# Third q/k weight unit brought into the opening interleave of modulation and projection; modulation turns moved to banks 6 and 7

A Trainium2 kernel in raw Bass, reviewed for correctness before it was run.

## The reference

~~~python
import math, functools
import jax, jax.numpy as jnp
from jax import lax
import numpy as np
D_MODEL = 1024
BATCH = 1
SEQ = 1024
DEPTH = 1
DEC_BATCH = 8
DEC_SEQ = 4
PAST_LEN = 2048
PAGE_SIZE = 128
N_HEADS = 8
HEAD_DIM = 64
ATT_WIDTH = N_HEADS * HEAD_DIM
CONV_GROUPS = 8
CONV_GROUP_CH = 64
CONV_CH = CONV_GROUPS * CONV_GROUP_CH
CONV_WIDTH = 3
D_FF = 4 * D_MODEL
Q_BLOCK = 128
EPS = 1e-6
N_MOD = 6
SB_SCALE = 1.0 / math.sqrt(HEAD_DIM)
SB_BIAS_INIT = -8.0
IN_SPLITS = (ATT_WIDTH,) * 3 + (CONV_CH,) * 3 + (D_MODEL,) * 2
IN_WIDTH = sum(IN_SPLITS)
IN_OFFSETS = np.cumsum(IN_SPLITS)[:-1].tolist()
kernel_name = "stickbreak_shortconv_gated_hybrid_step"
def rms_norm(x, g):
    x32 = x.astype(jnp.float32)
    y = x32 * lax.rsqrt(jnp.mean(x32 * x32, axis=-1, keepdims=True) + EPS)
    return (y * g.astype(jnp.float32)).astype(x.dtype)
def ada_mod(c, w_ada, b_ada):
    m = jax.nn.silu(c) @ w_ada + b_ada
    return [t[:, None, :] for t in jnp.split(m, N_MOD, axis=-1)]
def project_in(h, w_in, q_norm_g, k_norm_g):
    b, t, _ = h.shape
    parts = jnp.split(h @ w_in, IN_OFFSETS, axis=-1)
    q = rms_norm(parts[0].reshape(b, t, N_HEADS, HEAD_DIM), q_norm_g)
    k = rms_norm(parts[1].reshape(b, t, N_HEADS, HEAD_DIM), k_norm_g)
    v = parts[2].reshape(b, t, N_HEADS, HEAD_DIM)
    return q, k, v, parts[3], parts[4], parts[5], parts[6], parts[7]
def stick_breaking(z, valid):
    log_beta = jax.nn.log_sigmoid(z)
    log_keep = jnp.where(valid, jax.nn.log_sigmoid(-z), 0.0)
    suffix = lax.cumsum(log_keep, axis=z.ndim - 1, reverse=True) - log_keep
    return jnp.where(valid, jnp.exp(log_beta + suffix), 0.0)
def sb_logits(q, k, sb_bias):
    z = jnp.einsum('bqhd,bkhd->bhqk', q, k).astype(jnp.float32) * SB_SCALE
    return z + sb_bias.astype(jnp.float32)[None, :, None, None]
def sb_attention_prompt(q, k, v, sb_bias):
    b, t, h, d = q.shape
    key_pos = jnp.arange(t)
    def block(i):
        start = i * Q_BLOCK
        qb = lax.dynamic_slice_in_dim(q, start, Q_BLOCK, axis=1)
        z = sb_logits(qb, k, sb_bias)
        q_pos = start + jnp.arange(Q_BLOCK)
        valid = key_pos[None, :] < q_pos[:, None]
        a = stick_breaking(z, valid).astype(v.dtype)
        return jnp.einsum('bhqk,bkhd->bqhd', a, v)
    o = lax.map(block, jnp.arange(t // Q_BLOCK))
    return jnp.moveaxis(o, 0, 1).reshape(b, t, h, d)
def sb_attention_sample(q, k_new, v_new, sb_bias, k_past, v_past):
    p = k_past.shape[1]
    t = q.shape[1]
    z = jnp.concatenate([sb_logits(q, k_past, sb_bias), sb_logits(q, k_new, sb_bias)], axis=-1)
    key_pos = jnp.arange(p + t)
    q_pos = p + jnp.arange(t)
    valid = key_pos[None, :] < q_pos[:, None]
    a = stick_breaking(z, valid).astype(v_new.dtype)
    return (jnp.einsum('bhqk,bkhd->bqhd', a[..., :p], v_past)
            + jnp.einsum('bhqk,bkhd->bqhd', a[..., p:], v_new))
def short_conv(u, prev, w, bias):
    t = u.shape[1]
    win = jnp.concatenate([prev.astype(u.dtype), u], axis=1)
    y = bias + sum(w[j] * win[:, j:j + t] for j in range(CONV_WIDTH))
    return y, win[:, -(CONV_WIDTH - 1):]
def merge_branches(o_att, y_conv, ga, gb, w_att_out, w_conv_out, w_o):
    b, t = y_conv.shape[:2]
    ya = o_att.reshape(b, t, ATT_WIDTH) @ w_att_out
    yb = y_conv @ w_conv_out
    return (jax.nn.sigmoid(ga) * ya + jax.nn.sigmoid(gb) * yb) @ w_o
def sqrelu_mlp(h, w1, w2):
    return jnp.square(jax.nn.relu(h @ w1)) @ w2
def decoder_layer(x, c, attend, conv_prev, rms_g1, rms_g2, w_ada, b_ada, w_in, q_norm_g, k_norm_g, sb_bias,
                  conv_w, conv_b, w_att_out, w_conv_out, w_o, w_mlp1, w_mlp2):
    sh1, sc1, gt1, sh2, sc2, gt2 = ada_mod(c, w_ada, b_ada)
    h = rms_norm(x, rms_g1) * (1 + sc1) + sh1
    q, k, v, hc, bgate, cgate, ga, gb = project_in(h, w_in, q_norm_g, k_norm_g)
    o_att = attend(q, k, v, sb_bias)
    yc, conv_state = short_conv(cgate * hc, conv_prev, conv_w, conv_b)
    x = x + gt1 * merge_branches(o_att, bgate * yc, ga, gb, w_att_out, w_conv_out, w_o)
    h2 = rms_norm(x, rms_g2) * (1 + sc2) + sh2
    x = x + gt2 * sqrelu_mlp(h2, w_mlp1, w_mlp2)
    return x, k, v, conv_state
def setup_inputs(seed: int = 0) -> dict:
    key = jax.random.key(seed)
    ks = jax.random.split(key, 24)
    n_pages = PAST_LEN // PAGE_SIZE
    n_used = DEC_BATCH * n_pages
    n_phys = n_used + max(1, n_used // 4)
    f32 = jnp.float32
    nrm = lambda k, s, scale: jax.random.normal(k, s, f32) * scale
    page_table = jax.random.permutation(ks[7], n_phys)[:n_used].reshape(DEC_BATCH, n_pages).astype(jnp.int32)
    return {
        "x_prompt": nrm(ks[0], (BATCH, SEQ, D_MODEL), 1.0),
        "x_sample": nrm(ks[1], (DEC_BATCH, DEC_SEQ, D_MODEL), 1.0),
        "c_prompt": nrm(ks[2], (BATCH, D_MODEL), 1.0),
        "c_sample": nrm(ks[3], (DEC_BATCH, D_MODEL), 1.0),
        "cache_k": nrm(ks[4], (DEPTH, n_phys, PAGE_SIZE, N_HEADS, HEAD_DIM), 1.0),
        "cache_v": nrm(ks[5], (DEPTH, n_phys, PAGE_SIZE, N_HEADS, HEAD_DIM), 1.0),
        "state_conv": nrm(ks[6], (DEPTH, DEC_BATCH, CONV_WIDTH - 1, CONV_CH), 1.0),
        "page_table": page_table,
        "rms_g1": 1.0 + nrm(ks[8], (DEPTH, D_MODEL), 0.02),
        "rms_g2": 1.0 + nrm(ks[9], (DEPTH, D_MODEL), 0.02),
        "w_ada": nrm(ks[10], (DEPTH, D_MODEL, N_MOD * D_MODEL), 0.2 * D_MODEL ** -0.5),
        "b_ada": nrm(ks[11], (DEPTH, N_MOD * D_MODEL), 0.01),
        "w_in": nrm(ks[12], (DEPTH, D_MODEL, IN_WIDTH), D_MODEL ** -0.5),
        "q_norm_g": 1.0 + nrm(ks[13], (DEPTH, HEAD_DIM), 0.02),
        "k_norm_g": 1.0 + nrm(ks[14], (DEPTH, HEAD_DIM), 0.02),
        "sb_bias": SB_BIAS_INIT + nrm(ks[22], (DEPTH, N_HEADS), 0.1),
        "conv_w": nrm(ks[15], (DEPTH, CONV_WIDTH, CONV_CH), CONV_WIDTH ** -0.5),
        "conv_b": nrm(ks[16], (DEPTH, CONV_CH), 0.01),
        "w_att_out": nrm(ks[17], (DEPTH, ATT_WIDTH, D_MODEL), ATT_WIDTH ** -0.5),
        "w_conv_out": nrm(ks[18], (DEPTH, CONV_CH, D_MODEL), CONV_CH ** -0.5),
        "w_o": nrm(ks[19], (DEPTH, D_MODEL, D_MODEL), D_MODEL ** -0.5),
        "w_mlp1": nrm(ks[20], (DEPTH, D_MODEL, D_FF), D_MODEL ** -0.5),
        "w_mlp2": nrm(ks[21], (DEPTH, D_FF, D_MODEL), D_FF ** -0.5),
    }
def reference(x_prompt, x_sample, c_prompt, c_sample, cache_k, cache_v, state_conv, page_table,
              rms_g1, rms_g2, w_ada, b_ada, w_in, q_norm_g, k_norm_g, sb_bias, conv_w, conv_b,
              w_att_out, w_conv_out, w_o, w_mlp1, w_mlp2):
    yp, ys = x_prompt, x_sample
    bp, bs = x_prompt.shape[0], x_sample.shape[0]
    kp_l, vp_l, cp_l, ks_l, vs_l, cs_l = [], [], [], [], [], []
    for l in range(DEPTH):
        lw = (rms_g1[l], rms_g2[l], w_ada[l], b_ada[l], w_in[l], q_norm_g[l], k_norm_g[l], sb_bias[l],
              conv_w[l], conv_b[l], w_att_out[l], w_conv_out[l], w_o[l], w_mlp1[l], w_mlp2[l])
        conv0 = jnp.zeros((bp, CONV_WIDTH - 1, CONV_CH), yp.dtype)
        yp, kp, vp, cp = decoder_layer(yp, c_prompt, sb_attention_prompt, conv0, *lw)
        k_past = cache_k[l][page_table].reshape(bs, -1, N_HEADS, HEAD_DIM)
        v_past = cache_v[l][page_table].reshape(bs, -1, N_HEADS, HEAD_DIM)
        attend = functools.partial(sb_attention_sample, k_past=k_past, v_past=v_past)
        ys, kn, vn, cn = decoder_layer(ys, c_sample, attend, state_conv[l], *lw)
        kp_l.append(kp); vp_l.append(vp); cp_l.append(cp)
        ks_l.append(kn); vs_l.append(vn); cs_l.append(cn)
    return (yp, ys, jnp.stack(kp_l), jnp.stack(vp_l), jnp.stack(cp_l),
            jnp.stack(ks_l), jnp.stack(vs_l), jnp.stack(cs_l))
_drawn_inputs = setup_inputs
def setup_inputs(seed=0):
    import zlib
    import numpy as np
    out = dict(_drawn_inputs(seed))
    spreads = {}
    factors = {'cache_k': 8.0,
     'cache_v': 8.0,
     'rms_g2': 8.0,
     'b_ada': 2.856,
     'q_norm_g': 8.0,
     'k_norm_g': 2.93,
     'sb_bias': 8.0,
     'conv_b': 64.0,
     'w_att_out': 8.0,
     'state_conv': 5.905}
    for name, (base, spread) in spreads.items():
        noise = np.random.default_rng([zlib.crc32(name.encode()), seed]).standard_normal(out[name].shape)
        drawn = base * np.exp(spread * noise) if base else spread * noise
        out[name] = __import__('jax').numpy.asarray(drawn.astype(out[name].dtype))
    for name, factor in factors.items():
        out[name] = (out[name] * factor).astype(out[name].dtype)
    return out
~~~

## The kernel before

This version passed the check below.

Parts that the change does not touch are left out, as marked.

~~~python
from contextlib import ExitStack
from collections import namedtuple
import numpy as np
import concourse.bass as bass
from concourse import mybir
F32 = mybir.dt.float32
F32R = mybir.dt.float32r
I32 = mybir.dt.int32
ALU = mybir.AluOpType
ACT = mybir.ActivationFunctionType
ds = bass.ds
P = 128
D = 1024
SEQ = 1024
DEC_B = 8
DEC_T = 4
NS = DEC_B * DEC_T
T = SEQ + NS
NCH = 3
CH = T // NCH
LASTP = SEQ - 2 * CH
HD = 64
NH = 8
NPAIR = NH // 2
ATT = NH * HD
CONV = 512
CB = CONV // P
FF = 4096
DB = D // P
PAGES = 16
PAGE = 128
NPHYS = 160
EPS = 1e-6
NMOD = 6
PAIRS = FF // 256
HALF = T // 2
SUB = T // 4
GRP = 4
SCALE = 1.0 / float(np.sqrt(HD))
SMALL = {}
# ... lines 41 to 45 left out
N_SMALL = _at
TABLES = {}
# ... lines 48 to 52 left out
N_TABLES = _at
W_ADA, W_IN, W_MERGE, W_WO, W_M1, W_M2 = 0, 48, 88, 96, 104, 136
N_UNITS = 168
Group = namedtuple("Group", "kind u c bank eng at before")
def by_chunks(blocks):
    return [(b, c) for c in range(NCH) for b in blocks]
def by_blocks(blocks):
    return [(b, c) for b in blocks for c in range(NCH)]
MERGE_BLOCKS = (7, 0, 1, 2, 3, 4, 5, 6)
MERGE_ORDER = by_blocks(range(6)) + by_chunks((6, 7))
WO_ORDER = by_chunks((0, 1)) + by_blocks(range(2, 6)) + by_chunks((6, 7))
ADD_NTH, SQ_NTH, SUM_NTH = {}, {}, {}
# ... lines 65 to 71 left out
SQ_USERS = list(SQ_NTH)
PLAIN = 2
Product = namedtuple("Product", "weights tokens eng")
PRODUCTS = (Product("A11", "B11", "a"), Product("A12", "B21", "d"), Product("S2", "T2", "d"), Product("S1", "T1", "a"),
# ... lines 76 to 82 left out
class Plan:
# ... lines 84 to 122 left out
        n = len(self.groups)
        both = banks if kind == "s" else (banks[(n - self.base) % len(banks)],)
        before = sorted({self.held[x] for x in both if x in self.held})
        self.groups.append(Group(kind, u, c, both[0], eng, self.counts[eng] + 1, before))
        self.counts[eng] += 1
        for x in both:
            self.held[x] = (eng, self.counts[eng])
        for x in u if isinstance(u, tuple) else (u,):
            self.end[x] = n + 1
    def start(self, name):
        self.base = len(self.groups)
        self.phase[name] = (self.base, dict(self.counts))
    def build(self):
        self.start("qk")
        a6 = (0, 1, 2, 3, 4, 5)
        for u, c in by_blocks((0, 1)):
            if c < 2:
                self.add("qk", u, c, "d", a6)
        for u in (0, 1):
            self.add("qk", u, 2, "d", a6)
        for u, c in by_blocks(range(2, 8)):
            self.add("qk", u, c, "d", a6)
        self.start("v")
        for t in range(9):
            self.add("v", (8, 9, 10, 11), t, "a", a6)
        self.start("mix")
        for i in range(12):
            for c in range(NCH):
                self.add(("hc", "C", "B")[i % 3], 12 + i, c, "add"[i % 3], (0, 1))
        for i in range(16):
            for c in range(NCH):
                self.add("gate", 24 + i, c, "a", (0, 1))
        b5 = (0, 1, 2, 3, 4)
        self.start("merge")
        for b, c in MERGE_ORDER:
            self.add("ya", self.merge0 + b, c, "d", b5)
# ... lines 159 to 171 left out
            elif kind == "m1":
                for j, product in enumerate(PRODUCTS):
                    at += at % 2
                    self.add("s", (), (p, j), product.eng, (at % 8, at % 8 + 1))
                    at += 2
                    self.half_end[self.half_at["s", p, j]] = len(self.groups)
            else:
                for d in range(DB):
                    for c in range(NCH):
                        self.add("m2", self.m2_unit[p, d // 4], (p, d, c), "d", (at % 8,))
                        at += 1
                    self.half_end[self.half_at["m2", p, d // 4, d // 2 % 2]] = len(self.groups)
    def half_free(self, i):
        return self.half_end[i - 4] if i >= 4 else self.end[self.mlp0 - 2 + i // 2]
    def free_at(self, u):
        before = u - 6 if u in (12, 13) else u - 2
        return self.end[before] if before >= 0 else 0
PLAN = Plan()
GROUPS = PLAN.groups
GROUP_OF = {(x.kind, *x.c): n for n, x in enumerate(GROUPS) if x.kind in ("m1", "s", "m2")}
HALVES = PLAN.halves
BY_ACT = [*range(14, 42)]
def plain_unit(i):
    return HALVES[i].what in (0, 1) and HALVES[i].u in [PLAN.m1_unit[p, q] for p in range(PLAIN) for q in (0, 1)]
def splits_of(u):
    if u < PLAN.mlp0:
        return u + 1
    return PLAN.mlp0 + max(i + 1 for i, x in enumerate(HALVES) if x.u == u)
def tiles_before(p):
    return 6 * min(p, PLAIN) + 4 * max(p - PLAIN, 0)
Tile = namedtuple("Tile", "n block half at")
TILES = {1: Tile(0, 0, 0, 1), 4: Tile(1, 1, 1, 2), 5: Tile(2, 0, 1, 1), 6: Tile(3, 1, 0, 0)}
T_AT = {GROUP_OF["m1", 0, 0, 0] + 3 + n: n for n in range(9)}
T_AT.update({GROUP_OF["m2", 0, d, 2]: n for d, n in ((0, 9), (2, 10), (4, 11), (6, 12))})
T_AT.update({GROUP_OF["s", PLAIN, 0]: 13, GROUP_OF["s", PLAIN, 3]: 14})
T_HIGH = {g: {2: 0, 4: 1, 8: 2, 13: 3}[n] for g, n in T_AT.items() if n in (2, 4, 8, 13)}
Step = namedtuple("Step", "p i c n final")
STEPS = []
# ... lines 210 to 214 left out
NSTEP = len(STEPS)
ITEMS = [(g, j) for g in (0, 1) for j in range(-1, PAGES)]
NITEM = len(ITEMS)
TICKS = 51
MIX0 = PLAN.phase["mix"][0]
DENSE_A, DENSE_B, ITEM_AT, TURN_AT, ADA_AT, ADA_TURN_AT = {}, {}, {}, {}, {}, {}
# ... lines 221 to 244 left out
SLOTS = ("scores", "dense_a", "sturn", "sscore", "turn", "dense_b", "ada", "sav", "av")
def place(k, what):
    return k * len(SLOTS) + SLOTS.index(what)
PLACE_OF_GROUP = {}
# ... lines 249 to 259 left out
RAW = raw_order()
RAW_OF = {x: i for i, x in enumerate(RAW)}
NRAW = 3
ADA_FIRST = [m for b in range(DB) for m in (b, DB + b)]
ADA_ORDER = ADA_FIRST + [m for kind, m in RAW if kind == "ada"]
ADA_NTH = {m: i for i, m in enumerate(ADA_ORDER)}
# ... lines 266 to 273 left out
KV = kv_order()
KV_OF = {x[:2]: i for i, x in enumerate(KV)}
NKV = 3
# ... lines 277 to 291 left out
def program(nc, a):
    ctx = ExitStack()
    with ctx:
# ... lines 295 to 326 left out
        W = here[0]
# ... lines 328 to 338 left out
        AT = [inw(f"AT{s}", [P, 512], F32) for s in (0, 1)]
# ... lines 340 to 343 left out
        ring_at = top[0]
        ring = [inw(f"ring{s}", [P, GRP, 512], F32) for s in range(NKV)]
        gt_at = top[0]
        gt = [inw(f"gt{s}", [P, T], F32) for s in (0, 1)]
        up_at = top[0]
        up = inw("up", [P, SEQ + 2], F32)
        us = inw("us", [P, DEC_B, 6], F32)
        osel = inw("osel", [P, ATT], F32)
        xt = inw("xt", [P, DB, T], F32, at=W)
        wvH = inw("wvH", [P, DB, ATT], F32R, at=sets_at)
        wvL = inw("wvL", [P, DB, ATT], F32R, at=ring_at + 8192)
        rst = inw("rst", [P, T], F32, at=up_at)
        hs = inw("hs", [P, DB, NS], F32, at=gt_at)
        pair = [inw(f"pair{s}", [P, 2, P], F32, at=gt_at + 1024 * (s + 1)) for s in (0, 1)]
        sqx = [put(f"sqx{b}", [P, T], F32, at=hid0 + 4 * T * (DB + b)) for b in range(DB)]
        pre_at = [act8_at + 4 * T * b for b in range(DB)] + [at_at, at_at + 4096] + [ring_at + 4096 * b for b in range(6)]
        pre = [put(f"pre{n}", [P, 1024], F32, at=at) for n, at in enumerate(pre_at)]
        qsq = [inw(f"qsq{s}", [P, CH], F32, at=at_at + 1408 * s) for s in (0, 1)]
        qrs = [inw(f"qrs{s}", [P, CH], F32, at=at_at + 1408 * (2 + s)) for s in (0, 1)]
        qsqH = inw("qsqH", [P, 2, CH], F32R, at=gt_at)
        qsqL = inw("qsqL", [P, 2, CH], F32R, at=gt_at + 8 * CH)
        oyH = inw("oyH", [P, DB, T], F32R, at=W)
        oyL = inw("oyL", [P, DB, T], F32R, at=W + 4 * DB * T)
        h2H = inw("h2H", [P, DB, T], F32R, at=W)
        h2L = inw("h2L", [P, DB, T], F32R, at=W + 4 * DB * T)
        top[0] = W + 8 * DB * T
        hid_at = (hid0 + 24 * T * 2, top[0])
        sc = [inw(f"sc{s}", [P, CH], F32) for s in range(3)]
        sq = [inw(f"sq{s}", [P, CH], F32) for s in (0, 1)]
        rst2 = inw("rst2", [P, T], F32)
        hs2 = inw("hs2", [P, DB, NS], F32)
        top[0] = hid_at[1] + 16 * T
        smp = [inw(f"smp{s}", [P, NS], F32) for s in (0, 1)]
# ... lines 377 to 395 left out
        psum = ctx.enter_context(nc.psum_tensor("psum", [P, 8, 512], F32))
        bank = [psum[:, b, :] for b in range(8)]
        sz_ps, ada_ps, st_ps, o_ps = bank[2][:, 0:P], bank[3][:, 0:P], bank[4][:, 0:P], bank[6][:, 0:P]
        O_ps, g_ps = bank[7], bank[7][:, 0:64]
        def sm(name, lo=0, hi=None):
            b, e = SMALL[name]
            return small[:, b + lo:e if hi is None else b + hi]
# ... lines 403 to 406 left out
        gate_dram = nc.dram_tensor("gate_scratch", (16, P, T), F32).ap()
        yc_dram = nc.dram_tensor("yc_scratch", (CB, P, T), F32).ap()
        S = {n: ctx.enter_context(nc.semaphore(n)) for n in """
# ... lines 410 to 424 left out
        QK_N = 24
# ... lines 426 to 448 left out
        def _(sp):
            sp.dma_start(small[:, :], a["small"]).then_inc(S["small_in"], 16)
            def load_raw(i):
                kind, n = RAW[i]
                if i >= NRAW:
                    before, m = RAW[i - NRAW]
                    if before == "dense":
                        sp.wait_ge(S["split"], splits_of(m))
                    else:
                        sp.wait_ge(S["ada_done"], ADA_NTH[m] + 1)
                unit = PLAN.where[n] if kind == "dense" else W_ADA + n
                sp.dma_start(raw[i % NRAW][:, :], a["weights"][unit]).then_inc(S[f"raw_in{i % NRAW}"], 16)
            def load_kv(i):
                kind, m, _ = KV[i]
                g, j = ITEMS[m]
                if i >= NKV:
                    before, mm, _ = KV[i - NKV]
                    sp.wait_ge(S["s_z"] if before == "k" else S["s_av"], mm + 1)
                elif i > 0:
                    sp.wait_ge(S["dense_done"], MIX0)
                else:
                    sp.wait_ge(S["ada_done"], 16)
                    sp.wait_ge(S["tables_in"], 32)
                cols = (g * PAGES + j) * GRP
                numbers = nc.values_load_multi_w_load_instructions(
                    pages[0:1, cols:cols + GRP], engines=(mybir.EngineType.SP,), min_val=0, max_val=NPHYS - 1)[1]
                cache = a["cache_k"] if kind == "k" else a["cache_v"]
                for s, page in enumerate(numbers):
                    sp.dma_start(ring[i % NKV][:, s, :], cache[page, :, :]).then_inc(S[f"kv_in{i % NKV}"], 16)
            for b in range(DB):
                sp.dma_start(xt[:, b, :], a["xT"][:, b, :]).then_inc(S[f"x_in{b}"], 16)
            order = load_order()
            load_raw(0)
            load_raw(1)
            for n, m in enumerate(ADA_FIRST):
                sp.dma_start(pre[n][:, :], a["weights"][W_ADA + m]).then_inc(S[f"ada_in{n}"], 16)
            sp.dma_start(tables[:, :], a["tables"]).then_inc(S["tables_in"], 16)
            sp.dma_start(pages[:, :], a["pages"]).then_inc(S["tables_in"], 16)
            for i in range(2, RAW_OF["dense", 14]):
                load_raw(i)
            for _, which, i in order:
                if which:
                    load_kv(i)
                else:
                    load_raw(i)
            done = max(i for _, which, i in order if not which) + 1
            sp.wait_ge(S["z_done"], 2 * NSTEP)
            sp.wait_ge(S["s_z"], NITEM)
            sp.wait_ge(S["kout"], 16 * NPAIR)
            sp.wait_ge(S["spill1"], 16 * CB)
            for b in range(CB):
                sp.dma_start(act8[:, NPAIR + b, :], yc_dram[b]).then_inc(S["yc_in"], 16)
            def load_gates(x):
                if x < 5:
# ... lines 503 to 540 left out
        def _(pool):
            steps = [0]
            def mark(inst):
                inst.then_inc(S["pool_step"], 1)
                steps[0] += 1
            mark(pool.memset(zero[:, :], 0.0))
            mark(pool.memset(eps[:, :], EPS))
            mark(pool.memset(ones[:, :], 1.0))
            mark(pool.memset(cT[:, :, :], 0.0))
            pool.wait_ge(S["pool_step"], steps[0])
            pool.sem_inc(S["consts"], 1)
            def split(u):
                i = RAW_OF["dense", u]
                free = PLAN.free_at(u)
# ... lines 555 to 560 left out
                else:
                    mark(pool.tensor_tensor(wh[u % 2][:, :], src[:, :], zero[:, 0:1].to_broadcast([P, 1024]), ALU.add))
                    pool.wait_ge(S["pool_step"], steps[0])
                pool.tensor_tensor(wl[u % 2][:, :], src[:, :], wh[u % 2][:, :].bitcast(F32), ALU.subtract)\
                    .then_inc(S["split"], 1)
            def split_v(u):
                i = RAW_OF["dense", u]
                n = slice((u - 8) * P, (u - 7) * P)
                pool.wait_ge(S["h_lo"], 2 * DB)
                pool.wait_ge(S["h_sample"], 1)
                pool.wait_ge(S[f"raw_in{i % NRAW}"], 16 * (i // NRAW + 1))
                src = raw[i % NRAW][:, :].rearrange("p (k n) -> p k n", k=DB)
                mark(pool.tensor_tensor(wvH[:, :, n], src, zero[:, 0:1].unsqueeze(2).to_broadcast([P, DB, P]), ALU.add))
                pool.wait_ge(S["pool_step"], steps[0])
                pool.tensor_tensor(wvL[:, :, n], src, wvH[:, :, n].bitcast(F32), ALU.subtract).then_inc(S["split"], 1)
            for u in range(2, 8):
                split(u)
            for u in range(8, 12):
                split_v(u)
            def weights_a(k):
                st = STEPS[k]
                for h in (0, 1):
                    x = 2 * k + h
                    b = beta[x % 4]
                    pool.wait_ge(S["scan_done"], x + 1)
                    pool.tensor_tensor(b[:, 1:st.n + 1], b[:, 1:st.n + 1], kb[x % 4][:, 0:st.n], ALU.mult)\
                        .then_inc(S["a_done"], 1)
            def sample_a(m):
                n = NS if ITEMS[m][1] < 0 else PAGE
                b = sbeta[m % 2]
                pool.wait_ge(S["s_scan"], m + 1)
# ... lines 592 to 606 left out
            def weight_sums(p):
# ... lines 608 to 613 left out
                if p > PLAIN:
                    pool.wait_ge(S["split"], PLAN.mlp0 + PLAN.half_at["s", p - 1, 4] + 1)
                else:
                    pool.wait_ge(S["hid_lo"], tiles_before(PLAIN))
                mark(pool.tensor_tensor(s3[:, :], a11, a21, ALU.subtract))
                pool.wait_ge(S["pool_step"], steps[0])
                mark(pool.tensor_tensor(a21, a21, a22, ALU.add))
                pool.wait_ge(S["pool_step"], steps[0])
                pool.wait_ge(S["split"], PLAN.mlp0 + first + 2)
                mark(pool.tensor_tensor(a11, a21, a11, ALU.subtract))
                pool.wait_ge(S["pool_step"], steps[0])
                pool.tensor_tensor(a12, a12, a11, ALU.subtract).then_inc(S["weight_sums"], 1)
                pool.wait_ge(S["weight_sums"], p - PLAIN + 1)
            for i, half in enumerate(HALVES):
                if half.what == "S2":
                    weight_sums(half.pair)
                if plain_unit(i):
                    if half.what == 0:
                        pool.wait_ge(S["split_high"], len(BY_ACT) + i + 2)
                        x, xl = wh[i // 2 % 2][:, :], wl[i // 2 % 2][:, :]
                        pool.tensor_tensor(xl, source_of(i, 1024), x.bitcast(F32), ALU.subtract).then_inc(S["split"], 2)
                    continue
                pool.wait_ge(S["split_high"], len(BY_ACT) + i + 1)
                x, xl = place_of(i)
                pool.tensor_tensor(xl, source_of(i), x.bitcast(F32), ALU.subtract).then_inc(S["split"], 1)
        @block.tensor
        def _(pe):
            pe.wait_ge(S["consts"], 1)
            def release(g):
                for eng, at in GROUPS[g].before:
                    pe.wait_ge(S["bank_dve"] if eng == "d" else S["bank_act"], at)
            def three(out, triples, within=None, ready=None):
                n, end = 0, 3 * len(triples) - 1
                for xh, xl, yh, yl in triples:
                    if ready:
                        ready(n // 3)
                    for x, y in ((xh, yh), (xl, yh), (xh, yl)):
                        mm = pe.matmul(out, x, y, start=n == 0, stop=n == end)
                        n += 1
                    if within:
                        within(n // 3 - 1)
                return mm
            def wcols(u, kt, lo=0, width=P):
                at = kt * width + lo
                return wh[u % 2][:, at:at + P], wl[u % 2][:, at:at + P]
            def dense(g, src_h, src_l, kts=range(DB), within=None):
                u, c = GROUPS[g].u, GROUPS[g].c
                pe.wait_ge(S["split"], u + 1)
                release(g)
                three(bank[GROUPS[g].bank][:, 0:CH],
                      [(*wcols(u, kt), src_h[:, kt, chunk(c)], src_l[:, kt, chunk(c)]) for kt in kts], within)\
                    .then_inc(S["dense_done"], 1)
            def ada(m, out):
                n = ADA_NTH[m]
                if n < 16:
                    pe.wait_ge(S[f"ada_in{n}"], 16)
                    src = pre[n]
                else:
                    i = RAW_OF["ada", m]
                    pe.wait_ge(S[f"raw_in{i % NRAW}"], 16 * (i // NRAW + 1))
                    src = raw[i % NRAW]
                for kt in range(DB):
                    at = 32 * (kt % 4)
                    mm = pe.matmul(out[at:at + 32, :], cT[:, kt, :], src[:, kt * P:(kt + 1) * P],
                                   start=kt < 4, stop=kt >= 4, tile_position=(0, at))
                mm.then_inc(S["ada_done"], 1)
            for b in range(0, DB, 2):
                pe.wait_ge(S["squares_added"], b // 2 + 1)
                for c in range(NCH):
                    mm = pe.matmul(bank[c][:, 0:CH], ones[:, :], sqx[b][:, chunk(c)], start=b == 0, stop=b == DB - 2)
                    if b == DB - 2:
                        mm.then_inc(S["rms_done"], 1)
            pe.wait_ge(S["c_ready"], 1)
            def first_units(kt, groups):
                pe.wait_ge(S["h_lo"], 2 * kt + 1)
                for g in groups:
                    u, c = GROUPS[g].u, GROUPS[g].c
                    out = bank[GROUPS[g].bank][:, 0:CH]
                    x, xl = wcols(u, kt)
                    pe.matmul(out, x, hH[:, kt, chunk(c)], start=kt == 0, stop=False)
                    pe.matmul(out, xl, hH[:, kt, chunk(c)], start=False, stop=False)
                    mm = pe.matmul(out, x, hL[:, kt, chunk(c)], start=False, stop=kt == DB - 1)
                    if kt == DB - 1:
                        mm.then_inc(S["dense_done"], 1)
            for kt in range(DB + 2):
                if kt == 2:
                    pe.wait_ge(S["split"], 2)
                    pe.wait_ge(S["rstd"], NCH)
                if kt >= 2:
                    first_units(kt - 2, (0, 1))
                if kt < DB:
                    if kt >= 2:
                        pe.wait_ge(S["ada_copied"], kt - 1)
                    for x, m in enumerate((kt, DB + kt)):
                        ada(m, bank[6 + kt % 2][:, P * x:P * x + P])
                if kt >= 2:
                    first_units(kt - 2, (2, 3))
                if kt < DB:
                    pe.wait_ge(S["ada_copied"], kt + 1)
                    if kt >= 2:
                        pe.wait_ge(S["mods_done"], 2 * kt - 2)
                    for x in (0, 1):
                        mm = pe.matmul(bank[4 + kt % 2][:, 16 * x:16 * x + 9], pair[kt % 2][:, x, :], sm("sel9"), start=True, stop=True)
                    mm.then_inc(S["ada_turned"], 1)
            pe.wait_ge(S["h_sample"], 1)
            pe.wait_ge(S["mods_done"], 16)
            def head_sums(g):
                pe.wait_ge(S["qk_sq_lo"], g + 1)
                if g >= 2:
                    pe.wait_ge(S["qk_rs"], g - 1)
                pe.matmul(bank[6 + g % 2][:, 0:CH], head_r[:, :], qsqH[:, g % 2, :], start=True, stop=False)
                pe.matmul(bank[6 + g % 2][:, 0:CH], head_r[:, :], qsqL[:, g % 2, :], start=False, stop=True)\
                    .then_inc(S["qk_sum"], 1)
            for g in range(4, QK_N):
                dense(g, hH, hL)
                if g == 6:
                    pe.wait_ge(S["head_ready"], 1)
                if g >= 6:
                    head_sums(g - 6)
            pe.wait_ge(S["split"], 12)
            for t in range(9):
                g = V0 + t
                rows = P if t < 8 else NS
                release(g)
                three(bank[GROUPS[g].bank][0:rows, :],
                      [(hH[:, kt, t * P:t * P + rows], hL[:, kt, t * P:t * P + rows], wvH[:, kt, :], wvL[:, kt, :])
                       for kt in range(DB)]).then_inc(S["dense_done"], 1)
                if t < 6:
                    head_sums(QK_N - 6 + t)
            pe.wait_ge(S["qk_ready"], QK_N)
            pe.wait_ge(S["bank_dve"], evictions("mix", "d"))
            pe.wait_ge(S["bank_act"], evictions("mix", "a"))
            def scores(k):
                st = STEPS[k]
                for h in (0, 1):
# ... lines 749 to 753 left out
                    if h == 1 and k - 1 in ADA_AT:
                        pe.wait_ge(S["ada_copied"], ADA_NTH[ADA_AT[k - 1]] - 7)
                    if h == 1 and k - 1 in ADA_TURN_AT:
                        pe.wait_ge(S["mods_done"], ADA_NTH[ADA_TURN_AT[k - 1]] + 1)
                    at = P * st.i + 512 * st.c
                    pe.matmul(bank[2 + h][:, 0:st.n], act8[half, st.p, P * st.i:P * st.i + P],
                              act8[half, NPAIR + st.p, at:at + st.n], start=True, stop=True).then_inc(S["z_done"], 1)
            def turn(k):
                st = STEPS[k]
                for h in (0, 1):
# ... lines 764 to 769 left out
                    for j in range(st.n // P):
                        mm = pe.transpose(bank[4 + h][:, j * P:(j + 1) * P], beta[x % 4][:, 1 + j * P:1 + (j + 1) * P], ident)
                    mm.then_inc(S["at_done"], 1)
            def values(k):
                st = STEPS[k]
# ... lines 775 to 778 left out
                for j in range(st.n // P):
                    for h in (0, 1):
# ... lines 781 to 783 left out
                        if j == st.n // P - 1:
                            mm.then_inc(S["av_done"], 1)
            def ada_turn(m, out):
                n = ADA_NTH[m]
                pe.wait_ge(S["ada_copied"], n - 7)
                pe.matmul(out[:, 0:9], ada_y[n % 2][:, :], sm("sel9"), start=True, stop=True).then_inc(S["ada_turned"], 1)
            def sample_scores(m, k):
                g, j = ITEMS[m]
# ... lines 792 to 800 left out
                for p in range(NPAIR):
                    for s in range(GRP):
                        keys = act8[:, NPAIR + p, samp] if j < 0 else ring[i % NKV][:, s, p * P:(p + 1) * P]
                        mm = pe.matmul(sz_ps[32 * s:32 * s + 32, 0:n], qb[:, GRP * g + s, 32 * p:32 * p + 32], keys,
                                       start=p == 0, stop=p == NPAIR - 1, tile_position=(0, 32 * s))
                mm.then_inc(S["s_z"], 1)
            def sample_turn(m, k):
                n = NS if ITEMS[m][1] < 0 else PAGE
# ... lines 809 to 814 left out
            def sample_values(m):
                g, j = ITEMS[m]
                pe.wait_ge(S["s_at"], m + 1)
                if j < 0:
                    if g:
                        pe.wait_ge(S["s_o"], g)
                    pe.matmul(O_ps[:, :], sAT[m % 2][0:NS, :], vsb[0:NS, 8, :], start=True, stop=False).then_inc(S["s_av"], 1)
                    return
                i = KV_OF["v", m]
                pe.wait_ge(S[f"kv_in{i % NKV}"], 64 * (i // NKV + 1))
                for s in range(GRP):
                    mm = pe.matmul(O_ps[32 * s:32 * s + 32, :], sAT[m % 2][:, 32 * s:32 * s + 32], ring[i % NKV][:, s, :],
                                   start=False, stop=j == PAGES - 1, tile_position=(0, 32 * s))
                mm.then_inc(S["s_av"], 1)
            def gather(g):
                pe.wait_ge(S["s_osel"], g + 1)
                if g:
                    pe.wait_ge(S["s_o"], g)
                for p in range(NPAIR):
                    mm = pe.matmul(g_ps[:, 16 * p:16 * p + 16], osel[:, p * P:(p + 1) * P], tb("selG"), start=True, stop=True)
                mm.then_inc(S["s_g"], 1)
            for k in range(TICKS):
                if k < NSTEP:
# ... lines 838 to 851 left out
                if k in ADA_AT:
                    pe.wait_ge(S["mods_done"], ADA_NTH[ADA_AT[k]])
                    pe.wait_ge(S["beta_done"], min(2 * k + 2, 2 * NSTEP))
                    ada(ADA_AT[k], ada_ps)
# ... lines 856 to 885 left out
            def split_done(i):
                pe.wait_ge(S["split"], PLAN.mlp0 + i + 1)
            def m1(g):
                p, q, c = GROUPS[g].c
# ... lines 890 to 904 left out
            def winograd(g):
# ... lines 906 to 912 left out
                for t in (0, 1):
                    cols = slice(SUB * t, SUB * t + SUB)
                    mm = three(bank[GROUPS[g].bank + t][:, 0:SUB],
                               [(w[:, kt * P:kt * P + P], wlow[:, kt * P:kt * P + P], y[:, kt, cols], yl[:, kt, cols]) for kt in range(4)])
                mm.then_inc(S["dense_done"], 1)
            def m2(g):
                p, d, c = GROUPS[g].c
# ... lines 920 to 936 left out
        def _(act):
# ... lines 938 to 941 left out
            def own():
                act.wait_ge(S["act_step"], steps[0])
            act.preload_act_table_set("sigmoid_and_others")
            act.wait_ge(S["small_in"], 16)
            act.wait_ge(S["consts"], 1)
            act.activation(cT[:, :, 0:9], sm("cT").rearrange("p (k c) -> p k c", k=DB), ACT.Sigmoid).then_inc(S["csig"], 1)
            act.preload_act_table_set("natural_log_exp_and_others")
            for b in range(DB):
                act.wait_ge(S[f"x_in{b}"], 16)
                act.activation(sqx[b][:, :], xt[:, b, :], ACT.Square).then_inc(S["squares"], 1)
            def first_inverse(c):
                act.wait_ge(S["rms_done"], c + 1)
                mark(act.activation(rst[:, chunk(c)], bank[c][:, 0:CH], ACT.Ln, scale=1.0 / D, bias=eps[:, :]))
                own()
                act.activation(rst[:, chunk(c)], rst[:, chunk(c)], ACT.Exp, scale=-0.5).then_inc(S["rstd"], 1)
            def pair_copy(b):
                act.wait_ge(S["ada_done"], 2 * b + 2)
                if b >= 2:
                    act.wait_ge(S["ada_turned"], b - 1)
                act.activation(pair[b % 2][:, :, :].rearrange("p a n -> p (a n)"), bank[6 + b % 2][:, 0:2 * P], ACT.Copy)\
                    .then_inc(S["ada_copied"], 1)
            def first_modulations(b):
                act.wait_ge(S["ada_turned"], b + 1)
                turned = bank[4 + b % 2]
                act.activation(mods[:, DB + b, :], turned[:, 16:25], ACT.Identity, scale=sm("g1", b, b + 1), bias=gain1[:, b:b + 1])\
                    .then_inc(S["mods_done"], 1)
                act.activation(mods[:, b, :], turned[:, 0:9], ACT.Identity, bias=sm("b_ada", b, b + 1)).then_inc(S["mods_done"], 1)
            def first_hi(b, x):
                cols = first_cols[x]
                act.wait_ge(S["scaled"], 2 * b + x + 1)
                act.activation(hH[:, b, cols], xt[:, b, cols], ACT.Identity, bias=mods[:, b, 0:1]).then_inc(S["h_hi"], 1)
            first_inverse(0)
            first_inverse(1)
            pair_copy(0)
            first_inverse(2)
            act.wait_ge(S["gain_ready"], 1)
            for b in range(DB):
                first_modulations(b)
                act.wait_ge(S["mods_done"], 2 * b + 2)
                first_hi(b, 0)
                if b + 1 < DB:
# ... lines 983 to 1018 left out
            act.preload_act_table_set("sigmoid_and_others")
            act.wait_ge(S["qk_ready"], QK_N)
            for p in range(NPAIR):
                act.dma_start(a["kT"][:, p, :], act8[:, NPAIR + p, :]).then_inc(S["kout"], 16)
# ... lines 1023 to 1025 left out
            def probability(k):
                st = STEPS[k]
                for h in (0, 1):
# ... lines 1029 to 1032 left out
                    act.activation(beta[x % 4][:, 1:st.n + 1], bank[2 + h][:, 0:st.n], ACT.Sigmoid,
                                   bias=sm("bias8", 2 * st.p + h, 2 * st.p + h + 1), scale=SCALE).then_inc(S["beta_done"], 1)
            def turned(k):
                n = STEPS[k].n
                act.wait_ge(S["at_done"], 2 * k + 2)
# ... lines 1038 to 1049 left out
            def split_high(g):
                if g + 1 in ends:
# ... lines 1052 to 1054 left out
                    act.wait_ge(S[f"raw_in{i % NRAW}"], 16 * (i // NRAW + 1))
                    act.activation(wh[u % 2][:, :], raw[i % NRAW][:, :], ACT.Copy).then_inc(S["split_high"], 1)
            def convolve_first(cb, g):
                w, bias = sm("conv_w", cb, cb + 1), sm("conv_b", cb, cb + 1)
# ... lines 1059 to 1156 left out
            def half_high(g):
                for i in freed.get(g, ()):
# ... lines 1159 to 1167 left out
                    if x.what in ("S1", "S2", "S3", "S4"):
                        act.wait_ge(S["weight_sums"], x.pair - PLAIN + 1)
                    else:
                        act.wait_ge(S[f"raw_in{j % NRAW}"], 16 * (j // NRAW + 1))
# ... lines 1172 to 1225 left out
        def _(dve):
# ... lines 1227 to 1231 left out
            def own():
                dve.wait_ge(S["dve_step"], steps[0])
            def f(t):
                return t.bitcast(F32)
# ... lines 1236 to 1240 left out
            dve.wait_ge(S["csig"], 1)
            tt(cT[:, :, 0:9], sm("cT").rearrange("p (k c) -> p k c", k=DB), cT[:, :, 0:9], ALU.mult).then_inc(S["c_ready"], 1)
            stt(gain1[:, :], sm("b_ada", 8, 16), 1.0, sm("g1"), ALU.add, ALU.mult).then_inc(S["gain_ready"], 1)
            mark(ts(b1[:, :], sm("b_ada", 32, 40), 1.0, None, ALU.add))
            own()
# ... lines 1246 to 1248 left out
            for u in (0, 1):
                dve.wait_ge(S[f"raw_in{u}"], 16)
                mark(cp(wh[u][:, :], raw[u][:, :]))
                own()
                tt(wl[u][:, :], raw[u][:, :], f(wh[u][:, :]), ALU.subtract).then_inc(S["split"], 1)
            def ada_copy(m, ps):
                n = ADA_NTH[m]
                dve.wait_ge(S["ada_done"], n + 1)
                dve.wait_ge(S["ada_turned"], max(n - 9, 8))
                cp(ada_y[n % 2][:, :], ps).then_inc(S["ada_copied"], 1)
            def modulation(m, ps):
                dve.wait_ge(S["ada_turned"], ADA_NTH[m] - 7)
                if 32 <= m < 40:
                    ts(mods[:, m, :], ps, b1[:, m - 32:m - 31], sm("g2", m - 32, m - 31), ALU.add, ALU.mult)\
                        .then_inc(S["mods_done"], 1)
                else:
                    ts(mods[:, m, :], ps, sm("b_ada", m, m + 1), None, ALU.add).then_inc(S["mods_done"], 1)
            def first_lo(b):
                dve.wait_ge(S["mods_done"], 2 * b + 2)
                for x, cols in enumerate(first_cols):
                    dve.wait_ge(S["h_hi"], 2 * b + x + 1)
# ... lines 1270 to 1272 left out
            for b in range(DB):
                dve.wait_ge(S["mods_done"], 2 * b + 1)
                for cols in first_cols:
                    stt(xt[:, b, cols], xt[:, b, cols], mods[:, DB + b, 0:1], rst[:, cols], ALU.mult, ALU.mult)\
# ... lines 1277 to 1286 left out
            dve.wait_ge(S["h_hi"], 2 * DB + 1)
            tt(hL[:, :, samp], hs[:, :, :], f(hH[:, :, samp]), ALU.subtract).then_inc(S["h_sample"], 1)
            def qk_block(g):
                return act8[:, GROUPS[g].u // 2 + NPAIR * (GROUPS[g].u % 2), chunk(GROUPS[g].c)]
            def normalise(g):
                dve.wait_ge(S["qk_rs"], g + 1)
                x = qk_block(g)
                stt(x, x, sm("gk" if GROUPS[g].u % 2 else "gq"), qrs[g % 2][:, :], ALU.mult, ALU.mult).then_inc(S["qk_ready"], 1)
            def low_square(g):
                dve.wait_ge(S["qk_sq_hi"], g + 1)
                tt(qsqL[:, g % 2, :], qsq[g % 2][:, :], f(qsqH[:, g % 2, :]), ALU.subtract).then_inc(S["qk_sq_lo"], 1)
            dve.wait_ge(S["tables_in"], 32)
            cp(head_r[:, :], tb("headones")).then_inc(S["head_ready"], 1)
# ... lines 1300 to 1309 left out
            dve.wait_ge(S["tables_in"], 32)
            dve.wait_ge(S["qk_ready"], QK_N)
            dve.wait_ge(S["dense_done"], MIX0)
            mark(dve.memset(qb[:, :, :], 0.0))
# ... lines 1314 to 1695 left out
OUTS = {
# ... lines 1697 to 1707 left out
def lay(x):
# ... lines 1709 to 1720 left out
    fill("gq", np.tile(x["q_norm_g"][0], 2)[:, None])
    fill("gk", np.tile(x["k_norm_g"][0], 2)[:, None])
    fill("bias8", np.broadcast_to(x["sb_bias"][0], (P, NH)))
    fill("biasrow", np.tile(np.repeat(x["sb_bias"][0], DEC_T), GRP)[:, None])
# ... lines 1725 to 1765 left out
def kernel(**inputs):
# ... lines 1767 to 1770 left out
    for name, arr in lay({n: np.asarray(v) for n, v in inputs.items()}).items():
        arrays["in_" + name] = arr
        aps[name] = nc.dram_tensor("in_" + name, arr.shape, mybir.dt.from_np(arr.dtype), kind="ExternalInput").ap()
    for name, shape in (("yT", (P, DB, T)), ("kT", (P, NPAIR, T)), ("v", (T, ATT)), ("tail", (P, CB, 18))):
        aps[name] = nc.dram_tensor("out_" + name, shape, F32, kind="ExternalOutput").ap()
# ... lines 1776 to 1779 left out
~~~

## The change

The opening phase interleaves the first modulation products with the q/k projection of units 0 and 1. This change adds unit 2 to that interleave, so that six groups fill banks 0 to 5 while the modulations arrive. Unit 2's split weights go into two buffers laid over the first two modulation weight tiles, which are free after two modulation products, and its raw load moves forward in the queue. The small turned modulations move into spare columns of banks 6 and 7, and the order of the third-chunk groups and the reuse of the weight buffers follow the new schedule.

~~~diff
--- before.py
+++ after.py
@@ -134,14 +134,14 @@
         self.phase[name] = (self.base, dict(self.counts))
     def build(self):
         self.start("qk")
         a6 = (0, 1, 2, 3, 4, 5)
-        for u, c in by_blocks((0, 1)):
+        for u, c in by_blocks((0, 1, 2)):
             if c < 2:
                 self.add("qk", u, c, "d", a6)
-        for u in (0, 1):
+        for u in (1, 0, 2):
             self.add("qk", u, 2, "d", a6)
-        for u, c in by_blocks(range(2, 8)):
+        for u, c in by_blocks(range(3, 8)):
             self.add("qk", u, c, "d", a6)
         self.start("v")
         for t in range(9):
             self.add("v", (8, 9, 10, 11), t, "a", a6)
@@ -183,9 +183,9 @@
                     self.half_end[self.half_at["m2", p, d // 4, d // 2 % 2]] = len(self.groups)
     def half_free(self, i):
         return self.half_end[i - 4] if i >= 4 else self.end[self.mlp0 - 2 + i // 2]
     def free_at(self, u):
-        before = u - 6 if u in (12, 13) else u - 2
+        before = u - 6 if u in (12, 13) else 0 if u == 4 else u - 2
         return self.end[before] if before >= 0 else 0
 PLAN = Plan()
 GROUPS = PLAN.groups
 GROUP_OF = {(x.kind, *x.c): n for n, x in enumerate(GROUPS) if x.kind in ("m1", "s", "m2")}
@@ -355,10 +355,11 @@
         rst = inw("rst", [P, T], F32, at=up_at)
         hs = inw("hs", [P, DB, NS], F32, at=gt_at)
         pair = [inw(f"pair{s}", [P, 2, P], F32, at=gt_at + 1024 * (s + 1)) for s in (0, 1)]
         sqx = [put(f"sqx{b}", [P, T], F32, at=hid0 + 4 * T * (DB + b)) for b in range(DB)]
-        pre_at = [act8_at + 4 * T * b for b in range(DB)] + [at_at, at_at + 4096] + [ring_at + 4096 * b for b in range(6)]
+        pre_at = [act8_at + 4 * T * b for b in (7, 6, 0, 1, 2, 3, 4, 5)] + [at_at, at_at + 4096] + [ring_at + 4096 * b for b in range(6)]
         pre = [put(f"pre{n}", [P, 1024], F32, at=at) for n, at in enumerate(pre_at)]
+        wxH, wxL = put("wxH", [P, 1024], F32R, at=pre_at[0]), put("wxL", [P, 1024], F32R, at=pre_at[1])
         qsq = [inw(f"qsq{s}", [P, CH], F32, at=at_at + 1408 * s) for s in (0, 1)]
         qrs = [inw(f"qrs{s}", [P, CH], F32, at=at_at + 1408 * (2 + s)) for s in (0, 1)]
         qsqH = inw("qsqH", [P, 2, CH], F32R, at=gt_at)
         qsqL = inw("qsqL", [P, 2, CH], F32R, at=gt_at + 8 * CH)
@@ -481,11 +482,13 @@
             load_raw(0)
             load_raw(1)
             for n, m in enumerate(ADA_FIRST):
                 sp.dma_start(pre[n][:, :], a["weights"][W_ADA + m]).then_inc(S[f"ada_in{n}"], 16)
+                if n == 1:
+                    load_raw(2)
             sp.dma_start(tables[:, :], a["tables"]).then_inc(S["tables_in"], 16)
             sp.dma_start(pages[:, :], a["pages"]).then_inc(S["tables_in"], 16)
-            for i in range(2, RAW_OF["dense", 14]):
+            for i in range(3, RAW_OF["dense", 14]):
                 load_raw(i)
             for _, which, i in order:
                 if which:
                     load_kv(i)
@@ -572,9 +575,14 @@
                 src = raw[i % NRAW][:, :].rearrange("p (k n) -> p k n", k=DB)
                 mark(pool.tensor_tensor(wvH[:, :, n], src, zero[:, 0:1].unsqueeze(2).to_broadcast([P, DB, P]), ALU.add))
                 pool.wait_ge(S["pool_step"], steps[0])
                 pool.tensor_tensor(wvL[:, :, n], src, wvH[:, :, n].bitcast(F32), ALU.subtract).then_inc(S["split"], 1)
-            for u in range(2, 8):
+            pool.wait_ge(S["ada_done"], 2)
+            pool.wait_ge(S["raw_in2"], 16)
+            mark(pool.tensor_tensor(wxH[:, :], raw[2][:, :], zero[:, 0:1].to_broadcast([P, 1024]), ALU.add))
+            pool.wait_ge(S["pool_step"], steps[0])
+            pool.tensor_tensor(wxL[:, :], raw[2][:, :], wxH[:, :].bitcast(F32), ALU.subtract).then_inc(S["split"], 1)
+            for u in range(3, 8):
                 split(u)
             for u in range(8, 12):
                 split_v(u)
             def weights_a(k):
@@ -654,8 +662,10 @@
                         within(n // 3 - 1)
                 return mm
             def wcols(u, kt, lo=0, width=P):
                 at = kt * width + lo
+                if u == 2:
+                    return wxH[:, at:at + P], wxL[:, at:at + P]
                 return wh[u % 2][:, at:at + P], wl[u % 2][:, at:at + P]
             def dense(g, src_h, src_l, kts=range(DB), within=None):
                 u, c = GROUPS[g].u, GROUPS[g].c
                 pe.wait_ge(S["split"], u + 1)
@@ -696,25 +706,23 @@
                     if kt == DB - 1:
                         mm.then_inc(S["dense_done"], 1)
             for kt in range(DB + 2):
                 if kt == 2:
-                    pe.wait_ge(S["split"], 2)
+                    pe.wait_ge(S["split"], 3)
                     pe.wait_ge(S["rstd"], NCH)
                 if kt >= 2:
-                    first_units(kt - 2, (0, 1))
+                    first_units(kt - 2, (0, 1, 2))
                 if kt < DB:
                     if kt >= 2:
-                        pe.wait_ge(S["ada_copied"], kt - 1)
+                        pe.wait_ge(S["mods_done"], 2 * kt - 2)
                     for x, m in enumerate((kt, DB + kt)):
                         ada(m, bank[6 + kt % 2][:, P * x:P * x + P])
                 if kt >= 2:
-                    first_units(kt - 2, (2, 3))
+                    first_units(kt - 2, (3, 4, 5))
                 if kt < DB:
                     pe.wait_ge(S["ada_copied"], kt + 1)
-                    if kt >= 2:
-                        pe.wait_ge(S["mods_done"], 2 * kt - 2)
                     for x in (0, 1):
-                        mm = pe.matmul(bank[4 + kt % 2][:, 16 * x:16 * x + 9], pair[kt % 2][:, x, :], sm("sel9"), start=True, stop=True)
+                        mm = pe.matmul(bank[6 + kt % 2][:, 256 + 16 * x:256 + 16 * x + 9], pair[kt % 2][:, x, :], sm("sel9"), start=True, stop=True)
                     mm.then_inc(S["ada_turned"], 1)
             pe.wait_ge(S["h_sample"], 1)
             pe.wait_ge(S["mods_done"], 16)
             def head_sums(g):
@@ -723,9 +731,9 @@
                     pe.wait_ge(S["qk_rs"], g - 1)
                 pe.matmul(bank[6 + g % 2][:, 0:CH], head_r[:, :], qsqH[:, g % 2, :], start=True, stop=False)
                 pe.matmul(bank[6 + g % 2][:, 0:CH], head_r[:, :], qsqL[:, g % 2, :], start=False, stop=True)\
                     .then_inc(S["qk_sum"], 1)
-            for g in range(4, QK_N):
+            for g in range(6, QK_N):
                 dense(g, hH, hL)
                 if g == 6:
                     pe.wait_ge(S["head_ready"], 1)
                 if g >= 6:
@@ -961,9 +969,9 @@
                 act.activation(pair[b % 2][:, :, :].rearrange("p a n -> p (a n)"), bank[6 + b % 2][:, 0:2 * P], ACT.Copy)\
                     .then_inc(S["ada_copied"], 1)
             def first_modulations(b):
                 act.wait_ge(S["ada_turned"], b + 1)
-                turned = bank[4 + b % 2]
+                turned = bank[6 + b % 2][:, 256:288]
                 act.activation(mods[:, DB + b, :], turned[:, 16:25], ACT.Identity, scale=sm("g1", b, b + 1), bias=gain1[:, b:b + 1])\
                     .then_inc(S["mods_done"], 1)
                 act.activation(mods[:, b, :], turned[:, 0:9], ACT.Identity, bias=sm("b_ada", b, b + 1)).then_inc(S["mods_done"], 1)
             def first_hi(b, x):
~~~

## The check

The check is the build for the chip, then a run in the instruction-level simulator with its race detector on. The run must end, and the outputs must be finite and agree with the reference within bounds. The ways it can end:

A. it passes
B. a data race: two accesses to the same memory (SBUF, PSUM or DRAM) that nothing orders, a PSUM bank conflict among them
C. a semaphore race: a wait that different increments can meet, or an increment or clear that is not ordered with a wait and can change what the wait sees
D. deadlock or hang: instructions wait on each other for ever, whether the build finds the cycle, the simulator stops, or the run times out
E. NaN or inf turns up in an output or on the way
F. wrong values: finite, but they differ from the reference by more than the check allows
G. a read of memory that was never written or still holds another tile's data, or an access out of bounds
H. the build refuses the kernel: no space, an operand or instruction that the hardware rules do not allow, or a check of the builder such as low-precision accumulation
I. the chip stops the program with an error

## The review, before the run

**Group plan.** Groups 0–5 are units 0, 1, 2 with c < 2, in banks 0–5. Groups 6, 7, 8 are (1,2), (0,2), (2,2), and units 3–7 fill 9–23, so `QK_N = 24` still holds. `end[1]` is 7 and `end[0]` is 8. `split(3)` therefore overwrites `wh[1]` after group 6, and `split(4)`, through `0 if u == 4`, overwrites `wh[0]` after group 7. Safe.

**Banks 0–5.** The RMS sums use banks 0–2, and PE waits `rstd` >= 3 before group 0. Banks 4 and 5 no longer hold turns, so no foreign `start=True` lands in an open accumulation. Safe.

**Banks 6 and 7.** `ada` writes columns 0–255, and `pair_copy` reads them after `ada_done` >= 2b+2. PE waits `ada_copied` >= kt+1, then writes columns 256–264 and 272–280. ACT reads those after `ada_turned`. PE returns to the bank two trips later, after `mods_done` >= 2kt-2, which is exactly the modulations of b = kt-2. The turn's `start` clears written-bits of finished groups only, and the data stays (the Trainium skill, "PSUM — Partial Sum Buffer"). Safe.

**Progress.** The earlier `mods_done` wait is already implied by `h_lo`. Pool needs `ada_done` >= 2 from kt = 0, and PE needs `split` >= 3 only at kt = 2. `load_raw(2)` has no wait. No cycle is visible.

**wxH and wxL.** They lie over `pre[0]` and `pre[1]`, in act8 blocks 7 and 6. Pool writes them after `ada_done` >= 2, so PE has finished reading the modulation weights. Blocks 6 and 7 take q/k results of units 5 and 7 (groups 15–17 and 21–23), after group 8, the last reader of `wx`. The other moved `pre` tiles are read before any group's `dense_done`. Each 4096-byte tile fits a 4224-byte block. Safe.

**Types and numerics.** Unit 2 uses the same Pool rounding add and subtraction into F32R as `split`, with the `pool_step` wait between. Safe.

**The `split` semaphore.** This deserves the least trust. DVE increments it for units 0 and 1, and Pool for the later units. Its readers treat the count as unit order: `sp.wait_ge(S["split"], splits_of(m))`, with `splits_of(u) = u + 1`. If the first raw slots hold units 0, 1, 2, as the fixed `raw_in0` to `raw_in2` uses imply, `load_raw(3)` waits for 1 before overwriting `raw[0]`. `load_raw(4)` waits for 2 before overwriting `raw[1]`.

Before the change, Pool's first increment came after `dense_done` >= `free_at(2)`. PE had by then waited `split` >= 2, so both DVE increments were ordered first. Now Pool waits only for `ada_done` >= 2 and `raw_in2`.

PE reaches that `ada_done` after `consts`, `squares_added`, `c_ready`, `ada_in0` and `ada_in1`. None of these follows DVE's splits. `c_ready` is raised earlier in DVE's program. The squares must be added before modulation work can start, most likely in the elided lines just ahead of the split loop. PE first waits on `split` at kt = 2, after the two products that release Pool.

Pool's increment is thus concurrent with DVE's two. The wait for 1 can be met by unit 2's split while DVE still reads `raw[0]`. The wait for 2 can be met by units 0 and 2 while `raw[1]` is in use. PE's wait for 3 needs all three and is sound.

In likely timing DVE finishes first: Pool starts later and does two 1024-column operations. The values would probably be right, and an observed overwrite is unlikely. The fault is a wait that two unordered increments can meet, which a race detector reports whatever the timing. A Pool wait for `split` >= 2 before its increment would restore the order.

**Residual doubt.** The elided q/k eviction loops could hard-code group numbers. The detector might also accept the observed order, or report the overwrite of `raw[0]` as a data race.

Chances: A 20%, B 7%, C 65%, D 3%, E 1%, F 2%, G 1%, H 1%, I 0%.

Forecast: C

## The result

The version failed with a semaphore race.

~~~text
SemaphoreRace: Pool (I-4302) increments semaphore 114:split from 2 to 3 and is not ordered after SP (I-214)'s wait for it >= 1, which can be met by DVE (I-20809) (incremented it to 1) and also by this update: on hardware the wait may pass after either.
~~~

## The repair

A later version passed the same check. Against the failing version:

~~~diff
--- before.py
+++ after.py
@@ -574,18 +574,19 @@
                 pool.wait_ge(S[f"raw_in{i % NRAW}"], 16 * (i // NRAW + 1))
                 src = raw[i % NRAW][:, :].rearrange("p (k n) -> p k n", k=DB)
                 mark(pool.tensor_tensor(wvH[:, :, n], src, zero[:, 0:1].unsqueeze(2).to_broadcast([P, DB, P]), ALU.add))
                 pool.wait_ge(S["pool_step"], steps[0])
                 pool.tensor_tensor(wvL[:, :, n], src, wvH[:, :, n].bitcast(F32), ALU.subtract).then_inc(S["split"], 1)
             pool.wait_ge(S["ada_done"], 2)
             pool.wait_ge(S["raw_in2"], 16)
             mark(pool.tensor_tensor(wxH[:, :], raw[2][:, :], zero[:, 0:1].to_broadcast([P, 1024]), ALU.add))
             pool.wait_ge(S["pool_step"], steps[0])
+            pool.wait_ge(S["split"], 2)
             pool.tensor_tensor(wxL[:, :], raw[2][:, :], wxH[:, :].bitcast(F32), ALU.subtract).then_inc(S["split"], 1)
             for u in range(3, 8):
                 split(u)
             for u in range(8, 12):
                 split_v(u)
             def weights_a(k):
                 st = STEPS[k]
                 for h in (0, 1):
                     x = 2 * k + h
@@ -895,19 +896,19 @@
                 pe.wait_ge(S["split"], PLAN.mlp0 + i + 1)
             def m1(g):
                 p, q, c = GROUPS[g].c
                 i = PLAN.half_at["m1", p, q, 0]
                 def ready(kt):
                     pe.wait_ge(S["h2_lo"], DB * c + (c == NCH - 1) + kt + 1)
                 split_done(i + 1)
                 release(g)
                 three(bank[GROUPS[g].bank][:, 0:CH],
-                      [(*wcols(i // 2, kt), h2H[:, kt, chunk(c)], h2L[:, kt, chunk(c)]) for kt in range(DB)],
+                      [(*wcols(i // 2 % 2, kt), h2H[:, kt, chunk(c)], h2L[:, kt, chunk(c)]) for kt in range(DB)],
                       sums_within(24 + g - MLP0) if g < MLP0 + 2 else None, ready if p == 0 and q == 0 else None)\
                     .then_inc(S["dense_done"], 1)
             def tokens(name):
                 if name[0] == "T":
                     n = int(name[1]) - 1
                     return tH[n], tL[n]
                 n, half = int(name[1]) - 1, int(name[2]) - 1
                 return quarter(0, n, half), quarter(1, n, half)
             def winograd(g):
~~~

## Which parts matter

Each of these was run through the same check:

- only the part of the repair at lines 583 to 583 (from `pool.tensor_tensor(wxL[:, :], raw[2][:, :], wxH[:, :].bitcast(F32), AL`) of the failing version: read memory that it had not written, or went out of bounds ("RuntimeError: Attempt to read data for sbuf tensor wxH_130 (id: 87) accessed memory that's potentially conflicting with /   - act8_70 (line 302, ")
- only the part of the repair at lines 904 to 904 (from `[(*wcols(i // 2, kt), h2H[:, kt, chunk(c)], h2L[:, kt, chunk(c)]) for `) of the failing version: failed with a semaphore race, as before

## Why

**The fault.** `split` is one counter whose value is read as unit order: `splits_of(u)` gives `u + 1` for the early units, and `load_raw` waits for that before it refills a raw slot. This holds only if the increments come in unit order. DVE makes the first two, in its loop `for u in (0, 1):`. Pool makes the third and the later ones.

Before the change, unit 2 went through Pool's `split(2)`, with `free = PLAN.free_at(u)` set to the end of unit 0's groups. PE had already passed `pe.wait_ge(S["split"], 2)` before those groups, so both DVE increments came first by construction.

The change drops that path for unit 2. Apart from waits on its own `pool_step`, Pool now waits only for `pool.wait_ge(S["ada_done"], 2)` and `pool.wait_ge(S["raw_in2"], 16)`. PE raises `ada_done` to 2 in trip `kt` = 0, and its first `split` wait comes in trip 2. The raw load comes from SP. No wait shown on this path puts Pool's increment after DVE's.

SP's wait for 1 guards the refill of the slot that held unit 0. DVE reads units 0 and 1 from `raw[0]` and `raw[1]`, so this is `load_raw(3)`. Either DVE's first increment or Pool's can bring the count to 1, which is what the message says. In the run DVE came first, since Pool raised the count "from 2 to 3". The report concerns missing order, not an observed overwrite. By the same reasoning the wait for 2 in front of `raw[1]`'s refill is exposed too; the tool printed only the first case.

**The repair of the race.** `pool.wait_ge(S["split"], 2)`, just before the instruction that carries the increment, removes it. Only DVE's two increments can meet that wait, so Pool's is always third. This is real ordering, not a silenced check. The rounding into `wxH` still runs beside DVE. The other part alone leaves the semaphore race as before.

**A second, separate fault.** With the added wait alone, the run ends on a read of `wxH` that conflicts with `act8`. The change put `if u == 2:` into the shared helper `wcols`. The repair shows that `m1` calls it with `i // 2`, a half-unit's index divided by two and not a dense unit number. When that is 2, the helper returns `wxH` and `wxL` instead of `wh[0]` and `wl[0]`, and by then that space belongs to `act8`.

`i // 2 % 2` passes only 0 or 1, so `m1` never takes the special case, and `wh[u % 2]` selects the same buffers as before. This line has nothing to do with the reported race, but the passing version needed both parts.

**Not settled.** The lines of `split` that use `free` are left out, as is the order of `HALVES`. Which `m1` product reaches 2 is therefore not counted out here.

## On a chip

The race could do harm: if Pool finished its split before DVE finished unit 0's, SP could refill `raw[0]` while DVE still reads it and `wh[0]` or `wl[0]` could be wrong; the message says the wait "may pass after either" on hardware, and the Trainium skill's page "Trainium Architecture — The Big Picture" says that the engines run in parallel and synchronise only through semaphores. How likely that timing is has not been shown, since the simulated run had DVE first. By the code, the second fault does not depend on that timing: the `m1` product would multiply by whatever `act8` held.

## The review in hindsight

The forecast was right, for the reported reason. The deciding step was to ask what ordered Pool's first `split` increment before and after the change: "PE first waits on `split` at kt = 2, after the two products that release Pool." It also named the two raw slots at risk and the Pool wait for 2 that the repair adds.

One statement did not hold: the review called group 8 "the last reader of `wx`". Its judgement "The values would probably be right" can stand for the race alone, not for the whole version. The `m1` product also reaches `wxH`, through `wcols(i // 2, kt)`. That call is in lines left out, so missing it is no fault.

A hint was visible: for the plain units Pool reads `wh[i // 2 % 2]` and writes `wl[i // 2 % 2]`, so their consumer must read those buffers, and `wcols` is a shared helper that it might use with a half-unit's index. The callers not seen belonged under "Residual doubt", which of the lines left out named only the eviction loops.

## What to carry to other kernels

When a change starts one engine's work earlier, list the waits that went away and ask which increments of a shared counter they had kept in order. A counter read as "units done" by several engines needs each handover between incrementing engines ordered by a wait; a final wait for the total does not protect the waits for smaller values. When a special case for one index goes into a shared helper, check every caller for what its index means: here the same number was a dense unit in one place and a half-unit's index divided by two in another. A first failure can hide a second, as the run with only the added wait showed.
